# A change to a kernel

A Trainium2 kernel in raw Bass. Each change is traced through the code before it is run; then its result is given, and at the end why.

## The inputs

From the reference program:

~~~python
D_MODEL = 1024
BATCH = 1
SEQ = 512
DEPTH = 1
DEC_BATCH = 8
DEC_SEQ = 1
PAST_LEN = 4096
PAGE_SIZE = 128
GDN_HEADS = 4
GDN_DK = 128
GDN_DV = 128
CONV_W = 4
CHUNK = 64
MLA_HEADS = 4
Q_LORA = 384
KV_LORA = 256
QK_NOPE = 128
QK_ROPE = 64
V_HEAD = 128
ROPE_THETA = 10000.0
Q_BLOCK = 128
MEM_TOKENS = 256
MEM_HEADS = 4
MEM_HD = 128
D_FF = -(-8 * D_MODEL // (3 * 256)) * 256
EPS = 1e-6
GDN_QK = GDN_HEADS * GDN_DK
GDN_V = GDN_HEADS * GDN_DV
CONV_DIM = 2 * GDN_QK + GDN_V
MLA_QDIM = MLA_HEADS * (QK_NOPE + QK_ROPE)
MLA_KVDIM = MLA_HEADS * (QK_NOPE + V_HEAD)
MLA_SCALE = (QK_NOPE + QK_ROPE) ** -0.5
MEM_DIM = MEM_HEADS * MEM_HD
MIX_OUT = GDN_V + MLA_HEADS * V_HEAD
IN_SPLITS = (CONV_DIM, CONV_DIM + GDN_V, CONV_DIM + GDN_V + GDN_HEADS,
             CONV_DIM + GDN_V + 2 * GDN_HEADS, CONV_DIM + GDN_V + 2 * GDN_HEADS + Q_LORA)
IN_DIM = IN_SPLITS[-1] + KV_LORA + QK_ROPE
kernel_name = 'hybrid_gdn_mla_mem_decoder_step'
F32 = jnp.float32
~~~

The reference program's inputs, by name, type and shape:

~~~text
x_prompt: float32 [1, 512, 1024]
x_sample: float32 [8, 1, 1024]
cache_mla_ckv: float32 [1, 320, 128, 256]
cache_mla_kpe: float32 [1, 320, 128, 64]
cache_mem_k: float32 [1, 8, 256, 4, 128]
cache_mem_v: float32 [1, 8, 256, 4, 128]
state_gdn_S: float32 [1, 8, 4, 128, 128]
state_gdn_conv: float32 [1, 8, 3, 1536]
page_table: int32 [8, 32]
mem_prompt: float32 [1, 256, 1024]
norm_mix_g: float32 [1, 1024]
w_in: float32 [1, 1024, 2760]
gdn_conv_w: float32 [1, 4, 1536]
gdn_A_log: float32 [1, 4]
gdn_dt_bias: float32 [1, 4]
gdn_out_norm_g: float32 [1, 128]
mla_q_a_norm_g: float32 [1, 384]
mla_w_q_b: float32 [1, 384, 768]
mla_kv_a_norm_g: float32 [1, 256]
mla_w_kv_b: float32 [1, 256, 1024]
mla_qn_nope_g: float32 [1, 128]
mla_qn_rope_g: float32 [1, 64]
mla_kn_nope_g: float32 [1, 128]
mla_kn_rope_g: float32 [1, 64]
w_mix_out: float32 [1, 1024, 1024]
norm_mem_g: float32 [1, 1024]
mem_wq: float32 [1, 1024, 512]
mem_wk: float32 [1, 1024, 512]
mem_wv: float32 [1, 1024, 512]
mem_wo: float32 [1, 512, 1024]
mem_qn_g: float32 [1, 128]
mem_kn_g: float32 [1, 128]
norm_ffn_g: float32 [1, 1024]
ffn_w_gate: float32 [1, 1024, 2816]
ffn_w_up: float32 [1, 1024, 2816]
ffn_w_down: float32 [1, 2816, 1024]
~~~

## The kernel

This version passes the check below. Parts that the changes do not touch are left out, as marked.

~~~python
import concourse.bass as bass
from concourse import mybir
from contextlib import ExitStack
import numpy as np
F32 = mybir.dt.float32
F32R = mybir.dt.float32r
I32 = mybir.dt.int32
ALU = mybir.AluOpType
ACT = mybir.ActivationFunctionType
AX = mybir.AxisListType.X
RMAX = bass.bass_isa.ReduceOp.max
P = 128
DM = 1024
KD = DM // P
T = 512
NT = T // P
NB = 8
TA = T + NB
HALF_T = TA // 2
NTA = NT + 1
H = 4
HD = 128
# ... lines 23 to 28 left out
KL = 256
RO = 64
HALF = RO // 2
PAGES = 32
PG = 128
MEM = 256
NM = MEM // P
FF = 2816
NF = FF // P
EPS = 1e-6
NEG = -1e30
MLA_SCALE = (HD + RO) ** -0.5
MEM_SCALE = HD ** -0.5
LEVELS = 6
TAIL = 2 * H + QL + KL + RO
C_ID, C_ONE, C_CAUS, C_TRI, C_STR, C_LVL = 0, 128, 256, 384, 448, 512
C_D8 = C_LVL + 64 * LEVELS
# ... lines 46 to 52 left out
C_ALL = C_PICK + H * (NB + 1)
# ... lines 54 to 62 left out
    for at in (0, CH):
# ... lines 64 to 72 left out
        for at in (0, CH):
# ... lines 74 to 89 left out
class Steps:
    def __init__(self, eng, sem, at=0):
        self.eng, self.sem, self.n = eng, sem, at
    def __call__(self, ins):
        self.n += 1
        ins.then_inc(self.sem, 1)
        self.eng.wait_ge(self.sem, self.n)
# ... lines 97 to 103 left out
def build_in(nc, io, ctx):
    names = {}
    def sem(name):
        if name not in names:
            names[name] = nc.alloc_semaphore(name=name)
        return names[name]
# ... lines 110 to 115 left out
    bank = [ctx.enter_context(nc.psum_tensor(f"bank{i}", [P, 512], F32)) for i in range(8)]
    def b3(i, n, w, p=P, at=0):
        return bank[i][0:p, at:at + n * w].rearrange("p (n w) -> p n w", n=n)
    con = sb("con", [P, C_ALL])
    ident = con[:, C_ID:C_ID + P]
    ones = con[:, C_ONE:C_ONE + P]
# ... lines 122 to 142 left out
    def at(off, *dims, p=P):
        n = 1
        for d in dims:
            n *= d
        assert off + n <= ARENA, (off, dims)
        v = arena[0:p, off:off + n]
        if len(dims) == 2:
            v = v.rearrange("p (a b) -> p a b", a=dims[0])
        if len(dims) == 3:
            v = v.rearrange("p (a b c) -> p a b c", a=dims[0], b=dims[1])
        return v
# ... lines 154 to 157 left out
    def row(ap, p, n, w):
        return bc(ap.unsqueeze(1), p, n, w)
# ... lines 160 to 168 left out
    A_KV = 29316
# ... lines 170 to 183 left out
    convs = keep[:, 384:480].rearrange("p (c b) -> p c b", b=NB)
    gbs = keep[0:NB, 480:496].rearrange("p (a h) -> p a h", a=4)
# ... lines 186 to 189 left out
    x_t = io["x_prompt"].rearrange("o (t p) d -> (o t) p d", p=P)
    x_s = io["x_sample"].rearrange("b o d -> (b o) d")
# ... lines 192 to 201 left out
    def norm_transpose(tag, xs, gain, dst, ready, extra_sync, high, low):
# ... lines 203 to 205 left out
        ssq = small[:, 0:n]
# ... lines 207 to 264 left out
    eps = sb("eps", [P, 1])
# ... lines 266 to 321 left out
        for part, (k0, k1) in zip(h_low, ((0, K_CUT), (K_CUT, KD))):
# ... lines 323 to 330 left out
    kv = at(A_KV, NTA, KL + RO)
# ... lines 332 to 398 left out
    with nc.Block() as block:
# ... lines 400 to 548 left out
        def _(act):
# ... lines 550 to 583 left out
            def take(n):
                kind, t, a = PRODUCTS[n]
                rows = P if t < NT else NB
                act.wait_ge(s3_m, n + 1)
                nc.scalar.activation((kk if kind == "k" else vP)[0:rows, t, :], prep_bank(n)[0:rows, :], ACT.Copy).then_inc(s3_mk, 1)
                if kind == "k":
                    act.wait_ge(s3_mk, n - 2 * NTA + 1)
                    if t >= 2:
                        act.wait_ge(s3_kr, t - 1)
                    nc.scalar.activation(sq_k[t % 2], kk[:, t, :], ACT.Square).then_inc(s3_ks, 1)
            def weights_high(n):
                high, low, raw = PREP_W[n]
                for k in range(3 if n == 0 else 2):
                    dst = high[:, k, :] if n == 0 else high[:, k, :].rearrange("p (h w) -> p h w", h=H)
                    last = nc.scalar.activation(dst, raw[:, k], ACT.Copy)
                last.then_inc(s3_wh, 1)
# ... lines 600 to 659 left out
        def _(dve):
# ... lines 661 to 696 left out
            def rope(v, m, cos, sin):
                x1, x2 = v[:, :, :, 0:HALF], v[:, :, :, HALF:RO]
# ... lines 699 to 750 left out
            def sample_scores():
# ... lines 752 to 762 left out
                d8 = con[0:NB, C_D8:C_D8 + 32].rearrange("p (b h) -> p b h", b=NB)
# ... lines 764 to 859 left out
    def attention(tag, qT_of, kT_of, v_of, keys_of, scale, dst_of, rope_of=None, causal=False, base=0, beside=None, table=exp_only, outs=(5, 6)):
        items = [(h, t) for t in range(NT) for h in range(H)]
        n_items = len(items)
        prob = at(base, 3, 512)
# ... lines 864 to 867 left out
        with nc.Block() as block:
# ... lines 869 to 913 left out
            def _(act):
                table(act)
                for n in range(n_items + 3):
                    if n < n_items:
# ... lines 918 to 921 left out
                        nc.scalar.activation(prob[:, n % 3, 0:nk], bank[n % 3][:, 0:nk], ACT.Exp, bias=nbias[:, n % 3:n % 3 + 1],
                                             scale=scale, accum_out=total[:, n % 3:n % 3 + 1]).then_inc(a_exp, 1)
# ... lines 924 to 964 left out
    GROUP = 4
    BLOCK = P // GROUP
    kpage = [at(A_C + 16384 + r * 2048, PAGES // GROUP, GROUP * RO) for r in range(2)]
    c_in = [[nc.alloc_semaphore(name=f"pages_in_{r}_{g}") for g in range(PAGES // GROUP)] for r in range(2)]
    GROUPS_C = range(PAGES // GROUP)
    def load_pages(sp, i, r, groups=GROUPS_C):
# ... lines 971 to 1001 left out
    A_L = A_C + 20480
    kturn = at(A_L, 2, P)
    square = [at(A_L + 256 + n * 512, 512) for n in range(2)]
    nope = [at(A_L + 1280 + n * 128, PAGES, H) for n in range(2)]
    quads = at(A_L + 1536, KL)
    prob = at(A_L + 1792, PAGES + 1, H)
    score = at(A_L + 1924, PAGES + 1, H)
    ssq = [at(A_L + 2056 + n * 128, PAGES, H) for n in range(2)]
    pmax = at(A_L + 2312, 12)
    qpcur = [at(43176 + n * 2 * GROUP * H, 2, GROUP * H) for n in range(2)]
    block_of = at(43176 + 4 * GROUP * H, GROUP)
    A_R = A_L + 2340
    turned = [rounded(f"turned{n}", A_R + n * 512, 512) for n in range(2)]
# ... lines 1015 to 1043 left out
    al9 = sb("al9", [P, NB + 1, H])
# ... lines 1045 to 1053 left out
    class LateFeatures:
# ... lines 1055 to 1184 left out
        def step(dve, n, of):
# ... lines 1186 to 1223 left out
            if n == 5:
                hb = lambda v: v.rearrange("p (h b) -> p b h", h=H)
# ... lines 1226 to 1255 left out
            if n in (6, 7):
                half = n - 6
                dve.wait_ge(f_gp, 2 + half)
                nc.vector.tensor_tensor(dT[:, 8 * half:8 * half + 8, :], b3(7 - half, 8, CH), col(tmp2[:, 8 * half:8 * half + 8], P, 8, CH), ALU.subtract).then_inc(f_gt, 1)
# ... lines 1260 to 1267 left out
            if n == 11:
                nc.vector.tensor_tensor(dA, dA, row(con[:, C_STR:C_STR + CH], P, N2, CH), ALU.mult).then_inc(f_da, 1)
# ... lines 1270 to 1276 left out
            if c == 2 * H:
                r3 = ssml[:, 64:128].rearrange("p (c b) -> p c b", b=NB)
                dve.wait_ge(f_rs, 2 * H + 1)
                nc.vector.scalar_tensor_tensor(convs[:, 0:H, :], r3[:, 0:H, :], HD ** -0.5, convs[:, 0:H, :], ALU.mult, ALU.mult)
                nc.vector.tensor_tensor(convs[:, H:2 * H, :], r3[:, H:2 * H, :], convs[:, H:2 * H, :], ALU.mult)
    late_chain = [None]
    attention("mla", lambda h: qnT[:, h, :], lambda h: knT[:, h, :], lambda kt, h: vP[:, kt, h * HD:(h + 1) * HD],
# ... lines 1284 to 1289 stand in the diff
    p_t, p_h, p_e, p_kt, p_k, p_q, p_r, p_cur = (sem(f"page_{x}") for x in (
        "turned", "high", "taken", "rope_keys_turned", "keys", "squared", "summed", "queries"))
    p_kr = sem("page_rope_keys_read")
    w_mask, w_row, w_rowt, w_mul, w_rawd, w_highd, w_ready = (sem(f"keys_{x}") for x in (
        "row_masked", "row", "row_taken", "scaled", "turned", "high", "ready"))
    b_al, b_rs, b_mx, b_all, b_nb, b_exp, b_pv, b_qd, b_la, b_lat = (sem(f"soft_{x}") for x in (
        "lengths", "rstd", "maximum", "maximum_all", "bias", "exp", "values", "quadrants", "latent_sum", "latent"))
    g_cb, g_kv, g_pr, g_am, g_tk, g_as, g_l0, g_m, g_d, g_ks, g_o1, g_r, g_vn, g_vne, g_av, g_ss, g_rs, g_on, g_st, g_ot, g_y = (
# ... lines 1298 to 1302 left out
    CREDIT = 2
    SLOT_SOFT, SLOT_MAX, SLOT_EXP, SLOT_PV = 0, 2, 4, 6
    PV_PER = 4
# ... lines 1306 to 1312 stand in the diff
            load_pages(sp, 0, 0, GROUPS_C[1:])
            load_pages(sp, 0, 1)
            with sp.Fori(1, NB // 2) as i:
# ... lines 1316 to 1324 stand in the diff
                if taken is not None:
                    pe.wait_ge(p_e, taken)
                nc.tensor.transpose(bank[1][:, 0:P], cpage[r][:, n + 1, 0:P], ident)
                nc.tensor.transpose(bank[1][:, P:2 * P], cpage[r][:, n + 1, P:2 * P], ident).then_inc(p_t, 1)
            def turn_next(i, r, n):
                g = i * (2 * PAGES) + (r * PAGES + n)
                loads = i * (32 * GROUP) + 32 * GROUP
                if n == PAGES:
                    loads = i * (32 * GROUP) + (r + 1) * 32 * GROUP
                    r, n = 1 - r, 0
                if n % GROUP == 0:
                    pe.wait_ge(c_in[r][n // GROUP], loads)
                turn_pages(r, n, g)
            def rope_scores(b, r, g):
                pe.wait_ge(p_kt, b * (PAGES // GROUP) + g + 1)
# ... lines 1340 to 1345 left out
                last.then_inc(p_kr, 1)
# ... lines 1347 to 1453 left out
            pe.sem_inc(g_ks, 1)
            pe.wait_ge(c_in[0][0], 32 * GROUP)
            turn_pages(0, 0)
            for i in range(NB // 2):
                for r in range(2):
                    b = 2 * i + r
                    for p in range(PAGES // 2):
                        n = 2 * p
# ... lines 1462 to 1468 stand in the diff
                        if b and n == SLOT_QD + 1:
                            latent(b, 1 - r)
                        if p == B_ROW:
# ... lines 1472 to 1479 stand in the diff
            def soften(slot, m, q):
                if slot == SLOT_SOFT:
                    act.wait_ge(p_r, m * PAGES + CREDIT)
                    nc.scalar.activation(score[:, 0:PAGES, :], ssq[q][:], ACT.Ln, scale=1.0 / HD, bias=eps[:]).then_inc(sem("soft_ln"), 1)
                    act.wait_ge(sem("soft_ln"), m)
                    nc.scalar.activation(prob[:, 0:PAGES, :], score[:, 0:PAGES, :], ACT.Exp, scale=-0.5).then_inc(b_rs, 1)
                if slot == SLOT_EXP:
                    act.wait_ge(b_nb, m)
                    if m > 1:
                        act.wait_ge(b_pv, m - 1)
                    for h in range(H):
                        nc.scalar.activation(prob[:, :, h], score[:, :, h], ACT.Exp, bias=pmax[:, 8 + h:9 + h], scale=MLA_SCALE,
                                             accum_out=rsum[:, bass.ds(m, 1), h]).then_inc(b_exp, 1)
# ... lines 1493 to 1509 left out
            def take_high(g, n):
                act.wait_ge(p_t, g + 1)
                if g >= 2:
                    act.wait_ge(p_k, g - 1)
                nc.scalar.activation(turned[n % 2][:, 0:KL], bank[n % 2][:, 0:KL], ACT.Copy).then_inc(p_h, 1)
            def squares(i, r, n):
                g = i * (2 * PAGES) + (r * PAGES + n)
                act.wait_ge(p_k, g + 1)
                act.wait_ge(p_r, g + 1)
                keys = bank[2 + n % 2]
                nc.scalar.activation(square[n % 2], keys[:], ACT.Square)
                nc.scalar.activation(nope[r][:, n, :], keys[:].rearrange("p (h w) -> p h w", h=H)[:, :, 0], ACT.Copy).then_inc(p_q, 1)
            def next_keys(n, r, b):
# ... lines 1523 to 1525 left out
                if n == SLOT_HIGH:
                    act.wait_ge(w_rawd, 2 * b + 4)
                    nc.scalar.activation(w_high[1 - r][:], w_raw[1 - r].rearrange("p k w -> p (k w)"), ACT.Copy).then_inc(w_highd, 1)
            act.sem_inc(p_q, CREDIT)
            take_high(0, 0)
            take_high(1, 1)
            for i in range(NB // 2):
                for r in range(2):
# ... lines 1534 to 1540 stand in the diff
                        if b:
                            soften(n, b, 1 - r)
            soften(SLOT_SOFT, NB, 1)
            soften(SLOT_EXP, NB, 1)
        @block.gpsimd
        def _(pool):
            def soften(m):
                constant_wait(pool)
                pool.wait_ge(b_mx, m)
                nc.gpsimd.partition_all_reduce(pmax[:, 4:8], pmax[:, 0:4], P, RMAX).then_inc(b_all, 1)
            def lengths(m, q):
                refine = sem("soft_refine")
                r, t = prob[:, 0:PAGES, :], score[:, 0:PAGES, :]
                c = [nk.unsqueeze(2).broadcast_to([P, PAGES, H]) for nk in newton]
                constant_wait(pool)
                pool.wait_ge(p_r, m * PAGES + CREDIT)
                nc.gpsimd.tensor_tensor(nope[q], nope[q], row(al9[:, bass.ds(m, 1), :].rearrange("p b h -> p (b h)"), P, PAGES, H), ALU.mult)
                constant_wait(pool)
                pool.wait_ge(b_rs, m)
                nc.gpsimd.tensor_tensor(ssq[q], ssq[q], c[0], ALU.mult).then_inc(refine, 1)
                nc.gpsimd.tensor_tensor(t, r, r, ALU.mult).then_inc(refine, 1)
                constant_wait(pool)
                pool.wait_ge(refine, 5 * m - 4)
                nc.gpsimd.tensor_tensor(ssq[q], ssq[q], c[1], ALU.add).then_inc(refine, 1)
                constant_wait(pool)
                pool.wait_ge(refine, 5 * m - 2)
                nc.gpsimd.tensor_tensor(t, t, ssq[q], ALU.mult).then_inc(refine, 1)
                constant_wait(pool)
                pool.wait_ge(refine, 5 * m - 1)
                nc.gpsimd.tensor_tensor(t, t, c[2], ALU.add).then_inc(refine, 1)
                constant_wait(pool)
                pool.wait_ge(refine, 5 * m)
                nc.gpsimd.tensor_tensor(t, t, r, ALU.mult).then_inc(b_al, 1)
# ... lines 1574 to 1596 left out
            def next_keys(b, n):
# ... lines 1598 to 1600 left out
                for k in range(2):
                    nc.gpsimd.tensor_tensor(w_raw[n][:, k, :].rearrange("p (h w) -> p h w", h=H), wrow.rearrange("p (h w) -> p h w", h=H),
                                            col(qz9[:, bass.ds(b + 1, 1), k, :].rearrange("p a h -> p (a h)"), P, H, HD), ALU.mult).then_inc(w_mul, 1)
# ... lines 1604 to 1609 left out
                nc.gpsimd.tensor_tensor(w_low[n][:], w_raw[n].rearrange("p k w -> p (k w)"), w_high[n][:].bitcast(F32), ALU.subtract).then_inc(w_ready, 1)
            for i in range(NB // 2):
                for r in range(2):
# ... lines 1613 to 1615 left out
                    for k in range(2):
                        last = nc.gpsimd.tensor_tensor(qpcur[r][:, k, :].rearrange("p (n h) -> p n h", h=H), row(qparts[:, b, k, :], P, GROUP, H),
                                                       col(block_of, P, GROUP, H), ALU.mult)
                    last.then_inc(p_cur, 1)
                    nc.gpsimd.tensor_copy(cb, cv[:, :, bass.ds(b * CH, CH)]).then_inc(g_cb, 1)
                    out_norm(b)
                    if b:
                        lengths(b, 1 - r)
# ... lines 1624 to 1631 stand in the diff
                if slot == SLOT_MAX:
                    dve.wait_ge(b_al, m)
                    st = sem("soft_dve")
                    pe_ = bank[4 + q][:, 0:128].rearrange("p (n h) -> p n h", h=H)
                    nc.vector.tensor_tensor(score[:, 0:PAGES, :], nope[q], score[:, 0:PAGES, :], ALU.mult).then_inc(st, 1)
                    dve.wait_ge(st, 2 * m - 1)
                    nc.vector.tensor_tensor(score[:, 0:PAGES, :], pe_, score[:, 0:PAGES, :], ALU.add)
                    nc.vector.tensor_copy(score[:, PAGES, :], snew_of(m)).then_inc(st, 1)
                    dve.wait_ge(st, 2 * m)
                    nc.vector.tensor_reduce(pmax[:, 0:4], score.rearrange("p n h -> p h n"), AX, ALU.max).then_inc(b_mx, 1)
                if slot == SLOT_MAX + 1:
                    dve.wait_ge(b_all, m)
                    nc.vector.tensor_scalar(pmax[:, 8:12], pmax[:, 4:8], -MLA_SCALE, None, ALU.mult).then_inc(b_nb, 1)
                if slot == SLOT_QD:
                    dve.wait_ge(b_pv, m)
                    nc.vector.tensor_copy(quads, bank[4 + q][:, 0:KL]).then_inc(b_qd, 1)
                if slot == SLOT_QD + 2:
# ... lines 1649 to 1654 stand in the diff
                n = rows.stop - rows.start
                return col(v[rows, bass.ds(c * 2, 2)], n, 2, w)
            def two(v, w):
                return v.rearrange("p (j w) -> p j w", w=w)
            def gdn(n, c):
                chain = sem("gdn_dve")
                if n == 2 * B_TURN:
                    dve.wait_ge(g_pr, c + 1)
                    prod = G[1][:, 0:256].rearrange("p (j a w) -> p j a w", j=2, a=2)
                    nc.vector.tensor_tensor(amat, prod[:, :, 1, :], dA[:, bass.ds(c * 2, 2), :], ALU.mult).then_inc(chain, 1)
                    nc.vector.tensor_tensor(attn, prod[:, :, 0, :], dT[:, bass.ds(c * 2, 2), :], ALU.mult)
                    dve.wait_ge(chain, c * 5 + 1)
                    nc.vector.tensor_tensor(alev[:, 0, :, :], amat, row(con[:, C_LVL:C_LVL + CH], P, 2, CH), ALU.mult).then_inc(g_am, 1)
# ... lines 1668 to 1713 left out
                if n == 2 * B_OUT + 2:
                    dve.wait_ge(chain, c * 5 + 3)
                    for hh in range(2):
                        part = state[:, hh * 256:(hh + 1) * 256]
# ... lines 1718 to 1725 left out
            def take(g, n):
                dve.wait_ge(p_h, g + 1)
                t = turned[n % 2]
                nc.vector.tensor_tensor(t[:, KL:2 * KL], bank[n % 2][:, 0:KL], t[:, 0:KL].bitcast(F32), ALU.subtract).then_inc(p_e, 1)
            def turn_rope(b, r, n):
                if n % GROUP == 0:
                    g = n // GROUP
                    dve.wait_ge(c_in[r][g], (b // 2 + 1) * 32 * GROUP)
                    if b or g:
                        dve.wait_ge(p_kr, b * (PAGES // GROUP) + g)
                    nc.vector.transpose(kturn.rearrange("p k w -> p (k w)"), kpage[r][:, g, :].rearrange("p (q k w) -> p k q w", q=GROUP, k=2)).then_inc(p_kt, 1)
            def sum_squares(i, r, n):
                g = i * (2 * PAGES) + (r * PAGES + n)
                dve.wait_ge(p_q, g + (1 + CREDIT))
                nc.vector.tensor_reduce(ssq[r][:, n, :], square[n % 2].rearrange("p (h w) -> p h w", h=H), AX, ALU.add).then_inc(p_r, 1)
            nc.vector.memset(state[:], 0.0)
            nc.vector.tensor_reduce(block_of, ident.rearrange("p (n w) -> p n w", n=GROUP), AX, ALU.add)
            dve.sem_inc(p_r, CREDIT)
            for done in (g_st, g_rs, g_y, w_rowt, w_mask, w_row, w_ready):
                dve.sem_inc(done, 1)
            for done in (w_rawd, w_highd):
                dve.sem_inc(done, 2)
            nc.vector.memset(bank[4][:], 0.0)
            nc.vector.memset(bank[5][:], 0.0).then_inc(loop_ready, 1)
            take(0, 0)
            take(1, 1)
            for i in range(NB // 2):
# ... lines 1753 to 1789 stand in the diff
    yT_flat = yT[:].rearrange("p k n -> p (k n)")
    T_AT = [33600 + 1024 * t for t in range(NT)]
    y_high_of = [rounded(f"y_high{t}", a, KD * P)[:].rearrange("p (k n) -> p k n", k=KD) for t, a in enumerate(T_AT)]
    y_high_of.append(rounded("y_high_samples", 41792, KD * NB)[:].rearrange("p (k n) -> p k n", k=KD))
    hm_high_of = [rounded(f"rows_high{t}", a, KD * P)[:].rearrange("p (k n) -> p k n", k=KD) for t, a in enumerate(T_AT)]
    hm_high_of.append(rounded("rows_high_samples", 41856, KD * NB)[:].rearrange("p (k n) -> p k n", k=KD))
    hm_low = rounded("rows_low", A_H2, KD * TA)[:].rearrange("p (k n) -> p k n", k=KD)
# ... lines 1797 to 1809 left out
    wo = at(16528, H, DM)
    wo_low, wo_high = rounded("memory_out_low", 16528, H * DM), rounded("memory_out_high", 20624, H * DM)
    attn_lo, attn_high = yT_low[:, 0:H, :], yT_low[:, H:2 * H, :]
    A_KS, A_VS = 25300, 33492
    ks8, vs8 = at(A_KS, NB * NM, HW), at(A_VS, NB * NM, HW)
# ... lines 1815 to 1822 stand in the diff
    q_p, q_pe, q_ss, q_rs, q_n, q_t, q_te = (sem(f"memq_{x}") for x in (
        "product", "product_taken", "summed", "rstd", "normed", "turned", "turned_taken"))
# ... lines 1825 to 1844 left out
    class Project:
# ... lines 1846 to 1876 left out
        def inverse_norm(self, act, t):
            rows = P if t < NT else NB
            ssq, rstd = self.ssq[0:rows, t:t + 1], self.rstd[0:rows, t:t + 1]
# ... lines 1880 to 1882 left out
            nc.scalar.activation(ssq, ssq, ACT.Ln, scale=1.0 / DM, bias=eps[0:rows, :]).then_inc(self.chain, 1)
            act.wait_ge(self.chain, 2 * t + 2)
            nc.scalar.activation(rstd, ssq, ACT.Exp, scale=-0.5).then_inc(self.rs, 1)
# ... lines 1886 to 1891 left out
        def scale(self, dve, t):
            rows = P if t < NT else NB
            dve.wait_ge(self.rs, t + 1)
            if t >= 2:
                dve.wait_ge(self.turned, 2 * (t - 1))
            nc.vector.tensor_scalar(self.xn[0:rows, t % 2, :], x2[0:rows, t, :], self.rstd[0:rows, t:t + 1], None, ALU.mult).then_inc(self.scaled, 1)
        def evacuate(self, dve, t):
            rows = P if t < NT else NB
            for half in range(2):
                dve.wait_ge(self.turned, 2 * t + half + 1)
                nc.vector.tensor_tensor(hT2[:, 4 * half:4 * half + 4, t * P:t * P + rows], b3(6 + half, 4, P)[:, :, 0:rows],
                                        col(self.gain[:, 4 * half:4 * half + 4], P, 4, rows), ALU.mult).then_inc(self.taken, 1)
    mix = Project("mix", y_split, mix_rows, mix_part, 2 * H, g_mem, MIX_PIECES)
    M_BANK = (4, 5, 2, 3)
# ... lines 1906 to 1913 stand in the diff
            eng.wait_ge(wx_high[n], m + 1)
            (nc.vector if n == 0 else nc.gpsimd).tensor_tensor(W_LOW[n][:, c], W_RAW[n][:, c], W_HIGH[n][:, c].bitcast(F32),
                                                               ALU.subtract).then_inc(wx_split[n], 1)
# ... lines 1917 to 1931 stand in the diff
            sp.wait_ge(z6["updated"], SB)
            sp.dma_start(io["s_S"].rearrange("o b h k v -> k (o b h) v"), gst).then_inc(z6["out"], 16)
            sp.wait_ge(mix.done, 2 * NTA)
# ... lines 1935 to 1941 left out
            sp.wait_ge(m_pe, 4)
            sp.dma_start(io["p_mem_v"].rearrange("o b (t p) h w -> p (o b t) (h w)", p=P), mv).then_inc(m_out, 16)
            sp.wait_ge(z6["out"], 16)
# ... lines 1945 to 1953 stand in the diff
                    last = nc.tensor.matmul(bank[2][:, 64 + h * NB:64 + (h + 1) * NB], wvv[:, k, h * HD:(h + 1) * HD], latn[:, k, h, :], start=(k == 0), stop=(k == 1))
            last.then_inc(z6["mla"], 1)
# ... lines 1956 to 1961 stand in the diff
                    last = nc.tensor.matmul(bank[4 + m // 4 % 2][:, m % 4 * P:(m % 4 + 1) * P], kblk[:, m, :], tok6[:, 0, :], start=True, stop=True)
                last.then_inc(z6["outer"], 1)
            def queries(t):
# ... lines 1965 to 1972 left out
                for k in range(KD):
                    for m, (lo, wlo) in enumerate(THREE):
                        row_ = hm_low[:, k, t * P:t * P + rows] if lo else hm_high_of[t][:, k, :]
                        last = nc.tensor.matmul(bank[t % 2][0:rows, :], row_, eight((w3_high, w3_low)[wlo][0])[:, k, :],
                                                start=(k == 0 and m == 0), stop=(k == KD - 1 and m == 2))
                last.then_inc(q_p, 1)
# ... lines 1979 to 1994 stand in the diff
            outer(1)
            mix.products(pe, 6)
            mix.turn(pe, 0)
            outer(2)
            mix.products(pe, 7)
            mix.turn(pe, 1)
            outer(3)
# ... lines 2002 to 2008 left out
            pe.wait_ge(z6["updated"], SB)
# ... lines 2010 to 2035 left out
            for h in range(H):
# ... lines 2037 to 2039 left out
                for t in range(NTA):
                    rows = P if t < NT else NB
                    dst = bank[h % 2][:, t * P:(t + 1) * P] if t < NT else bank[2 + h % 2][:, 0:NB]
                    last = nc.tensor.transpose(dst, mq_of(t)[0:rows, h * HD:(h + 1) * HD], ident[0:rows, 0:rows])
                last.then_inc(q_t, 1)
        @block.scalar
        def _(act):
            st = Steps(act, sem("s6_act"))
            def rows_high(t):
                nc.scalar.activation(y_high_of[t], yT[:, :, t * P:t * P + (P if t < NT else NB)], ACT.Copy).then_inc(y_high, 1)
            def memory_rows_high(t):
                act.wait_ge(mix.taken, 2 * t + 2)
# ... lines 2052 to 2067 stand in the diff
            rows_high(NT)
            mix.inverse_norm(act, 1)
            act.wait_ge(mix.done, 5)
            memory_rows_high(0)
            act.wait_ge(mq_in, 16)
            weights_high(act, 2)
# ... lines 2074 to 2080 left out
            act.wait_ge(z6["out"], 16)
# ... lines 2082 to 2093 left out
            nc.scalar.activation(stats[:, 64:84], stats[:, 32:52], ACT.Exp, scale=-0.5).then_inc(q_rs, 1)
            act.wait_ge(m_ss, 1)
            st(nc.scalar.activation(stats[:, 96:104], stats[:, 88:96], ACT.Ln, scale=1.0 / HD, bias=eps[:]))
            nc.scalar.activation(stats[:, 104:112], stats[:, 96:104], ACT.Exp, scale=-0.5).then_inc(m_rs, 1)
        @block.gpsimd
        def _(pool):
            for n in range(1, 5):
                weights_low(pool, n)
# ... lines 2102 to 2112 stand in the diff
                nc.vector.tensor_tensor(yT_low[:, :, rows], yT[:, :, rows], y_high_of[t].bitcast(F32), ALU.subtract).then_inc(y_split, 1)
            def memory_rows_low(t):
# ... lines 2115 to 2152 stand in the diff
                st(nc.vector.tensor_tensor(o6, o6, s6, ALU.mult))
                nc.vector.scalar_tensor_tensor(yT[:, 0:H, T:TA], bh(o6).rearrange("p b h -> p h b"), g_out, zS[:, :, T:TA], ALU.mult, ALU.mult).then_inc(z6["mixed"], 1)
            def update(r):
                dve.wait_ge(z6["outer"], r + 1)
                for m in range(8 * r, 8 * r + 8):
                    nc.vector.scalar_tensor_tensor(gst[:, m, :], gst[:, m, :], bcg[:, 1, m:m + 1], bank[4 + m // 4 % 2][:, m % 4 * P:(m % 4 + 1) * P],
                                                   ALU.mult, ALU.add).then_inc(z6["updated"], 1)
            def take_queries(t):
# ... lines 2161 to 2167 left out
                return nc.vector.tensor_reduce(stats[:, t * H:(t + 1) * H], mq_sq, AX, ALU.add)
            rows_low(1)
            dve.wait_ge(x_back, 16 * NTA)
            mix.add(dve, 0)
            rows_low(2)
# ... lines 2173 to 2179 stand in the diff
            rows_low(NT)
            update(0)
            mix.scale(dve, 0)
            mix.add(dve, 5)
            update(1)
            mix.scale(dve, 1)
# ... lines 2186 to 2202 left out
            dve.wait_ge(z6["prompt_out"], 16)
# ... lines 2204 to 2214 left out
            for t in range(2, NTA):
                ins = take_queries(t)
# ... lines 2217 to 2306 left out
    with nc.Block() as block:
# ... lines 2308 to 2314 left out
        def _(pe):
            def spread(b):
# ... lines 2317 to 2373 left out
        def _(dve):
# ... lines 2375 to 2380 left out
            d8 = con[0:NB, C_D8:C_D8 + SB].rearrange("p (b h) -> p b h", b=NB)
# ... lines 2382 to 2389 left out
            def score(b):
                dve.wait_ge(v_b, b + 1)
                for m in range(NM):
                    ins = nc.vector.tensor_tensor(prod[:, m, :], bank[2 + b % 2][:], ks8[:, b * NM + m, :], ALU.mult)
# ... lines 2394 to 2398 left out
            for n in range(2 * NT):
# ... lines 2400 to 2410 left out
                if n + 2 == NB:
                    dve.wait_ge(v_all, 1)
                    for m in range(NM):
                        ins = nc.vector.tensor_tensor(s4[:, :, m, :], s4[:, :, m, :], rd3, ALU.subtract)
# ... lines 2415 to 2420 left out
            for m in range(NM):
                ins = nc.vector.tensor_tensor(s4[:, :, m, :], s4[:, :, m, :], rd3, ALU.mult)
# ... lines 2423 to 2428 left out
            for g in range(2):
                dve.wait_ge(v_ot, g + 1)
                for h in range(H):
                    ins = nc.vector.tensor_copy(yT[:, h, T + 4 * g:T + 4 * g + 4].unsqueeze(2),
# ... lines 2433 to 2445 left out
    EARLY_Y, EARLY_Z = 2 * H, H
    EARLY = EARLY_Y + EARLY_Z
# ... lines 2448 to 2564 left out
    def inner(low, k, cols):
        if low:
            return act_low[:, k * TA + cols.start:k * TA + cols.stop]
        part, first = (0, 0) if k < EARLY_Y else (1, EARLY_Y) if k < EARLY else (2, EARLY)
# ... lines 2569 to 2694 left out
def kernel(**inputs):
# ... lines 2696 to 2700 left out
    arrays, io = {}, {}
    for name, value in list(inputs.items()) + [("constants", constant_table(PAGES * PG))]:
        a = _np.ascontiguousarray(value)
        arrays[f"in_{name}"] = a
        io[name] = nc.dram_tensor(f"in_{name}", a.shape, _mybir.dt.from_np(a.dtype), kind="ExternalInput").ap()
    for name, shape in OUTS.items():
        io[name] = nc.dram_tensor(f"out_{name}", shape, F32, kind="ExternalOutput").ap()
# ... lines 2708 to 2710 left out
~~~

## The check

Each version is built for the chip and then run in the instruction-level simulator with its race detector on. The run must end, and the outputs must be finite and agree with the reference within bounds. A version can fail by a data race, a semaphore race, a deadlock, NaN or inf, wrong values, a read of memory that it has not written, or a refusal by the build. The simulator fills memory that was never written with NaN and refuses most reads of bytes that still belong to an earlier tile.

## Change 1, to the kernel above

~~~diff
--- before.py
+++ after.py
@@ -1284,6 +1284,24 @@
               lambda t: t + 1, MLA_SCALE, lambda h, t: yT[:, H + h, t * P:(t + 1) * P],
               rope_of=lambda h: (qpT[h], kpT), causal=True, base=12352, beside=LateFeatures, table=log_exp, outs=(5,))
     recycle()
+    A_X2, A_H2 = 0, 5120
+    x2 = at(A_X2, NTA, DM)
+    SB = NB * H
+    gst = at(20600, SB, HD)
+    m6 = 28800
+    bcg = at(m6, 2, SB)
+    dia = at(m6 + 64, 2, SB, p=NB)
+    kq = at(m6 + 128, 2, SB)
+    dT6 = at(m6 + 192, SB)
+    o6 = at(m6 + 480, SB)
+    s6 = at(m6 + 512, SB)
+    kdq = at(m6 + 640, SB)
+    MIX_AT, MIXH_AT = (12400, 16496), (29504, 37696)
+    mix_raw = [at(a, KD, 512) for a in MIX_AT]
+    x_back, st_in = nc.alloc_semaphore(name="x_back"), nc.alloc_semaphore(name="states_in")
+    wm_in = [[nc.alloc_semaphore(name=f"w_mix_in{a}_{c}") for c in range(n)] for a, n in ((0, 4), (1, 1))]
+    s_in, s_bc, s_kv, s_delta, s_x1, s_x2, s_x3 = (sem(f"tail_{x}") for x in (
+        "sample_inputs", "spread", "states_read", "delta", "maxima_turned", "maximum", "maximum_spread"))
     loop_ready = sem("loop_ready")
     def constant_wait(eng):
         eng.wait_ge(loop_ready, 1)
@@ -1306,7 +1324,10 @@
     PV_PARTS = -(-(PAGES + 1) // PV_PER)
     SLOT_QD = SLOT_PV + PV_PARTS
     B_TURN, B_FIRST, B_LEVEL, B_STATE, B_VNEW, B_OUT, B_TURN_OUT = 0, 1, 2, 10, 12, 13, 15
-    B_ROW, SLOT_HIGH = 9, 25
+    B_ROW, SLOT_HIGH, SLOT_SAMPLES = 9, 25, 27
+    KV_PARTS = (range(0, 14), range(14, 19), range(19, NB * H))
+    def g_of(b, n):
+        return b * PAGES + n
     with nc.Block() as block:
         @block.sync
         def _(sp):
@@ -1316,9 +1337,41 @@
                 for r in range(2):
                     sp.wait_ge(b_pv, 2 * i + (r - 1))
                     load_pages(sp, i, r)
-            sp.sem_inc(c_in[0][0], 32 * GROUP)
+            sp.wait_ge(g_cb, NB)
+            for t in range(NT):
+                sp.dma_start(x2[:, t, :], x_t[t, :, :]).then_inc(x_back, 16)
+            sp.dma_start(x2[0:NB, NT, :], x_s).then_inc(x_back, 16)
+            sp.wait_ge(b_pv, NB - 1)
+            sp.dma_start(gst, io["state_gdn_S"].rearrange("o b h k v -> k (o b h) v")).then_inc(st_in, 16)
+            w_mix = io["w_mix_out"].rearrange("o (k p) n -> p (o k) n", p=P)
+            sp.wait_ge(b_pv, NB)
+            for c in range(4):
+                sp.dma_start(mix_raw[0][:, 2 * c:2 * c + 2, :], w_mix[:, 2 * c:2 * c + 2, 0:512]).then_inc(wm_in[0][c], 16)
+            sp.dma_start(mix_raw[1], w_mix[:, :, 512:1024]).then_inc(wm_in[1][0], 16)
         @block.tensor
         def _(pe):
+            def sample_states(part):
+                if part == 0:
+                    pe.wait_ge(p_e, NB * PAGES)
+                    pe.wait_ge(s_in, 1)
+                    nc.tensor.matmul(bank[0][:, 0:2 * SB], ones[0:NB, :], dia.rearrange("p a c -> p (a c)"), start=True, stop=True)
+                    nc.tensor.matmul(bank[0][:, 2 * SB:3 * SB], ones, kdq, start=True, stop=True).then_inc(s_bc, 1)
+                    pe.wait_ge(st_in, 16)
+                for n in KV_PARTS[part]:
+                    last = nc.tensor.matmul(bank[4][:, 2 * n:2 * n + 2], gst[:, n, :], kq[:, :, n], start=True, stop=True)
+                if part == len(KV_PARTS) - 1:
+                    last.then_inc(s_kv, 1)
+            def maximum_turned():
+                pe.wait_ge(b_mx, NB)
+                nc.tensor.transpose(bank[1][0:H, 0:P], pmax[:, 0:4], ident).then_inc(s_x1, 1)
+            def maximum_spread():
+                pe.wait_ge(s_x2, 1)
+                nc.tensor.matmul(bank[1][:, P:P + H], ones[0:H, :], quads[0:H, 0:H], start=True, stop=True).then_inc(s_x3, 1)
+            def sample_turns():
+                pe.wait_ge(p_q, NB * PAGES + CREDIT)
+                pe.wait_ge(s_delta, 1)
+                nc.tensor.transpose(bank[3][0:SB, 0:P], dT6, ident)
+                nc.tensor.transpose(bank[3][0:SB, P:2 * P], kq[:, 0, :], ident)
             def turn_pages(r, n, taken=None):
                 nc.tensor.transpose(bank[0][:, 0:P], cpage[r][:, n, 0:P], ident)
                 nc.tensor.transpose(bank[0][:, P:2 * P], cpage[r][:, n, P:2 * P], ident).then_inc(p_t, 1)
@@ -1462,7 +1515,8 @@
                         page_products(i, r, n)
                         if n % GROUP == 2:
                             rope_scores(b, r, n // GROUP)
-                        turn_next(i, r, n + 2)
+                        if g_of(b, n + 2) < NB * PAGES:
+                            turn_next(i, r, n + 2)
                         for part in (n - SLOT_PV, n - SLOT_PV + 1):
                             if b and 0 <= part < PV_PARTS:
                                 values(b, 1 - r, part)
@@ -1472,8 +1526,14 @@
                             keys_row(b, 1 - r)
                         gdn(p, b)
                         page_products(i, r, n + 1)
+            sample_states(0)
+            maximum_turned()
+            sample_states(1)
+            maximum_spread()
+            sample_states(2)
             for part in range(PV_PARTS):
                 values(NB, 1, part)
+            sample_turns()
             latent(NB, 1)
         @block.scalar
         def _(act):
@@ -1534,7 +1594,8 @@
                     b = 2 * i + r
                     for n in range(PAGES):
                         g = i * (2 * PAGES) + (r * PAGES + n)
-                        take_high(g + 2, n)
+                        if g + 2 < NB * PAGES:
+                            take_high(g + 2, n)
                         squares(i, r, n)
                         gdn(n, b)
                         next_keys(n, r, b)
@@ -1624,8 +1685,6 @@
                         soften(b)
                     next_keys(b, 1 - r)
             out_norm(NB)
-            lengths(NB, 1)
-            soften(NB)
         @block.vector
         def _(dve):
             def soften(slot, m, q):
@@ -1649,6 +1708,56 @@
                     dve.wait_ge(b_la, m)
                     nc.vector.tensor_copy(lat[:, :, :, bass.ds(m, 1)].rearrange("p k h b -> p k (h b)"),
                                           bank[4 + q][:, KL:KL + 2 * H].rearrange("p (k h) -> p k h", k=2)).then_inc(b_lat, 1)
+            def bh(v):
+                return v.rearrange("p (b h) -> p b h", b=NB)
+            def hb(v):
+                return v.rearrange("p h b -> p b h")
+            def sample_inputs():
+                st = Steps(dve, sem("tail_inputs"))
+                d8 = con[0:NB, C_D8:C_D8 + SB].rearrange("p (b h) -> p b h", b=NB)
+                dve.wait_ge(p_kt, (NB - 1) * (PAGES // GROUP) + 3)
+                nc.vector.tensor_copy(bh(kq[:, 1, :]), hb(convs[:, 0:H, :]))
+                st(nc.vector.tensor_copy(bh(kq[:, 0, :]), hb(convs[:, H:2 * H, :])))
+                nc.vector.tensor_tensor(kdq, kq[:, 0, :], kq[:, 1, :], ALU.mult)
+                for a in range(2):
+                    last = nc.vector.tensor_tensor(bh(dia[:, a, :]), d8, row(gbs[:, a, :], NB, NB, H), ALU.mult)
+                last.then_inc(s_in, 1)
+            def last_maximum(m, q):
+                st = Steps(dve, sem("tail_maximum"))
+                r, t, u = prob[:, 0:PAGES, :], score[:, 0:PAGES, :], ssq[1 - q][:]
+                pe_ = bank[4 + q][:, 0:128].rearrange("p (n h) -> p n h", h=H)
+                dve.wait_ge(p_r, m * PAGES + CREDIT)
+                st(nc.vector.tensor_scalar(u, ssq[q][:], -0.5 / HD, -0.5 * EPS, ALU.mult, ALU.add))
+                st(nc.vector.tensor_tensor(nope[q], nope[q], row(al9[:, bass.ds(m, 1), :].rearrange("p b h -> p (b h)"), P, PAGES, H), ALU.mult))
+                dve.wait_ge(b_rs, m)
+                st(nc.vector.tensor_tensor(t, r, r, ALU.mult))
+                st(nc.vector.tensor_tensor(t, t, u, ALU.mult))
+                st(nc.vector.scalar_tensor_tensor(t, t, 1.5, r, ALU.add, ALU.mult))
+                st(nc.vector.tensor_tensor(t, nope[q], t, ALU.mult))
+                dve.wait_ge(p_kr, m * (PAGES // GROUP))
+                nc.vector.tensor_tensor(t, pe_, t, ALU.add)
+                st(nc.vector.tensor_copy(score[:, PAGES, :], snew_of(m)))
+                nc.vector.tensor_reduce(pmax[:, 0:4], score.rearrange("p n h -> p h n"), AX, ALU.max).then_inc(b_mx, 1)
+                dve.wait_ge(s_x1, 1)
+                st(nc.vector.tensor_reduce(pmax[0:H, 4:5], bank[1][0:H, 0:P], AX, ALU.max))
+                nc.vector.tensor_scalar(quads[0:H, 0:H], ident[0:H, 0:H], pmax[0:H, 4:5], None, ALU.mult).then_inc(s_x2, 1)
+                dve.wait_ge(s_x3, 1)
+                nc.vector.tensor_scalar(pmax[:, 8:12], bank[1][:, P:P + H], -MLA_SCALE, None, ALU.mult).then_inc(b_nb, 1)
+            def sample_delta():
+                st = Steps(dve, sem("tail_delta"))
+                dve.wait_ge(s_bc, 1)
+                st(nc.vector.tensor_copy(bcg.rearrange("p a c -> p (a c)"), bank[0][:, 0:2 * SB]))
+                st(nc.vector.tensor_copy(kdq, bank[0][:, 2 * SB:3 * SB]))
+                dve.wait_ge(s_kv, 1)
+                sk = bank[4][:, 0:2 * SB].rearrange("p (n a) -> p a n", a=2)
+                st(nc.vector.tensor_tensor(dT6, sk[:, 0, :], bcg[:, 1, :], ALU.mult))
+                st(nc.vector.tensor_tensor(bh(dT6), hb(convs[:, 2 * H:3 * H, :]), bh(dT6), ALU.subtract))
+                st(nc.vector.tensor_tensor(o6, sk[:, 1, :], bcg[:, 1, :], ALU.mult))
+                nc.vector.tensor_tensor(dT6, dT6, bcg[:, 0, :], ALU.mult).then_inc(s_delta, 1)
+                dve.wait_ge(s_delta, 1)
+                st(nc.vector.tensor_tensor(s6, dT6, kdq, ALU.mult))
+                st(nc.vector.tensor_tensor(o6, o6, s6, ALU.add))
+                nc.vector.tensor_tensor(s6, o6, o6, ALU.mult)
             def snew_of(m):
                 return snew9[:, bass.ds(m, 1), :].rearrange("p b h -> p (b h)")
             def per_token(v, c, rows=slice(0, P), w=HD):
@@ -1753,37 +1862,26 @@
                 for r in range(2):
                     b = 2 * i + r
                     for n in range(PAGES):
-                        take(i * (2 * PAGES) + (r * PAGES + n + 2), n)
+                        if g_of(b, n + 2) < NB * PAGES:
+                            take(g_of(b, n + 2), n)
                         turn_rope(b, r, n)
                         sum_squares(i, r, n)
                         gdn(n, b)
                         if b:
                             soften(n, b, 1 - r)
-            soften(SLOT_MAX, NB, 1)
-            soften(SLOT_MAX + 1, NB, 1)
+                        if b == NB - 1 and n == SLOT_SAMPLES:
+                            sample_inputs()
+            last_maximum(NB, 1)
+            sample_delta()
             soften(SLOT_QD, NB, 1)
             soften(SLOT_QD + 2, NB, 1)
     recycle()
-    A_X2, A_H2 = 0, 5120
-    x2 = at(A_X2, NTA, DM)
     hT2 = at(A_H2, KD, TA)
-    SB = NB * H
-    gst = at(20600, SB, HD)
     kblk = at(24704, SB, HD, p=SB)
-    m6 = 28800
-    bcg = at(m6, 2, SB)
-    dia = at(m6 + 64, 2, SB, p=NB)
-    kq = at(m6 + 128, 2, SB)
-    dT6 = at(m6 + 192, SB)
     tok6 = at(m6 + 224, 2, HD, p=SB)
-    o6 = at(m6 + 480, SB)
-    s6 = at(m6 + 512, SB)
     den6 = at(m6 + 544, SB)
     latn = at(m6 + 576, 2, H, NB)
-    kdq = at(m6 + 640, SB)
     HW = H * HD
-    MIX_AT, MIXH_AT = (12400, 16496), (29504, 37696)
-    mix_raw = [at(a, KD, 512) for a in MIX_AT]
     mix_low = [rounded(f"mix_low{n}", a, KD * 512) for n, a in enumerate(MIX_AT)]
     mix_high = [rounded(f"mix_high{n}", a, KD * 512) for n, a in enumerate(MIXH_AT)]
     yT_low = nc.alloc_sbuf_tensor_at("y_low", [P, 2 * H * TA], F32R, offset=yT_base)[:].rearrange("p (k n) -> p k n", k=2 * H)
@@ -1815,8 +1913,7 @@
     def mq_of(t):
         return mq4[:, t, :] if t < NT else mq_samples
     mem_in, mw_in, mq_in, wo_in = sem("memory_in"), [sem(f"memory_weights_in{n}") for n in range(2)], sem("w_memory_q_in"), sem("w_memory_out_in")
-    x_back, st_in, wm_in = sem("x_back"), sem("states_in"), [sem(f"w_mix_in{a}") for a in range(2)]
-    z6 = {n: sem(f"s6_{n}") for n in ("spread", "spread_done", "kv", "delta", "turned", "blocks", "outer", "updated", "o2", "o_sq",
+    z6 = {n: sem(f"s6_{n}") for n in ("blocks", "outer", "updated", "o_sq",
                                       "o_rs", "denominators", "latent", "mla", "mixed", "prompt_out", "out")}
     m_t, m_eh, m_e, m_p, m_pe, m_ss, m_rs, m_k, m_kt, m_out = (sem(f"memory_{x}") for x in (
         "turned", "turned_high", "turned_taken", "product", "product_taken", "summed", "rstd", "keys", "keys_turned", "out"))
@@ -1906,8 +2003,10 @@
     W_RAW = [x.rearrange("p k n -> p (k n)") for x in (mix_raw[0], mix_raw[1], wmq, wmk, wmv)]
     W_HIGH, W_LOW = mix_high + w3_high, mix_low + w3_low
     W_CHUNKS = [slice(c * 1024, (c + 1) * 1024) for c in range(4)]
-    def weights_high(act, n):
-        for c in W_CHUNKS:
+    def weights_high(act, n, landed=None):
+        for m, c in enumerate(W_CHUNKS):
+            if landed:
+                act.wait_ge(landed[m], 16)
             nc.scalar.activation(W_HIGH[n][:, c], W_RAW[n][:, c], ACT.Copy).then_inc(wx_high[n], 1)
     def weights_low(eng, n):
         for m, c in enumerate(W_CHUNKS):
@@ -1917,15 +2016,8 @@
     with nc.Block() as block:
         @block.sync
         def _(sp):
-            w_mix = io["w_mix_out"].rearrange("o (k p) n -> p (o k) n", p=P)
             def weights(dst, name, n):
                 return sp.dma_start(dst, io[name].rearrange("o (k p) n -> p (o k) n", p=P)).then_inc(n, 16)
-            sp.dma_start(mix_raw[0], w_mix[:, :, 0:512]).then_inc(wm_in[0], 16)
-            for t in range(NT):
-                sp.dma_start(x2[:, t, :], x_t[t, :, :]).then_inc(x_back, 16)
-            sp.dma_start(x2[0:NB, NT, :], x_s).then_inc(x_back, 16)
-            sp.dma_start(mix_raw[1], w_mix[:, :, 512:1024]).then_inc(wm_in[1], 16)
-            sp.dma_start(gst, io["state_gdn_S"].rearrange("o b h k v -> k (o b h) v")).then_inc(st_in, 16)
             sp.dma_start(io["p_S"].rearrange("o b h k v -> k (o b h) v"), state.rearrange("p (h w) -> p h w", h=H)).then_inc(z6["prompt_out"], 16)
             sp.wait_ge(mix.done, MIX_PIECES.index((NT, 0)) + 1)
             weights(wmq, "mem_wq", mq_in)
@@ -1945,9 +2037,7 @@
         @block.tensor
         def _(pe):
             nc.tensor.matmul(bank[2][:, 0:SB], ones, rsum[:, 1:NB + 1, :].rearrange("p b h -> p (b h)"), start=True, stop=True).then_inc(z6["denominators"], 1)
-            pe.wait_ge(z6["spread"], 1)
-            nc.tensor.matmul(bank[3][:, 0:2 * SB], ones[0:NB, :], dia.rearrange("p a c -> p (a c)"), start=True, stop=True)
-            nc.tensor.matmul(bank[3][:, 2 * SB:3 * SB], ones, kdq, start=True, stop=True).then_inc(z6["spread_done"], 1)
+            nc.tensor.matmul(bank[4][:, 0:SB], ones, s6, start=True, stop=True).then_inc(z6["o_sq"], 1)
             pe.wait_ge(z6["latent"], 1)
             for h in range(H):
                 for k in range(2):
@@ -1956,6 +2046,7 @@
             def outer(r):
                 if r == 0:
                     pe.wait_ge(z6["blocks"], 1)
+                    pe.wait_ge(z6["o_rs"], 1)
                 else:
                     pe.wait_ge(z6["updated"], 8 * r)
                 for m in range(8 * r, 8 * r + 8):
@@ -1979,16 +2070,7 @@
             mix.products(pe, 0, wx_split[0])
             mix.products(pe, 1)
             mix.products(pe, 2)
-            pe.wait_ge(st_in, 16)
-            for n in range(SB):
-                last = nc.tensor.matmul(bank[4][:, 2 * n:2 * n + 2], gst[:, n, :], kq[:, :, n], start=True, stop=True)
-            last.then_inc(z6["kv"], 1)
             mix.products(pe, 3)
-            pe.wait_ge(z6["delta"], 1)
-            nc.tensor.transpose(bank[3][0:SB, 0:P], dT6, ident)
-            nc.tensor.transpose(bank[3][0:SB, P:2 * P], kq[:, 0, :], ident).then_inc(z6["turned"], 1)
-            pe.wait_ge(z6["o2"], 1)
-            nc.tensor.matmul(bank[2][:, 128:128 + SB], ones, s6, start=True, stop=True).then_inc(z6["o_sq"], 1)
             mix.products(pe, 4, wx_split[1])
             outer(0)
             mix.products(pe, 5)
@@ -2052,16 +2134,15 @@
                 nc.scalar.activation(hm_high_of[t], hT2[:, :, t * P:t * P + (P if t < NT else NB)], ACT.Copy).then_inc(hm_high, 1)
             log_exp(act)
             rows_high(0)
-            act.wait_ge(wm_in[0], 16)
-            weights_high(act, 0)
+            weights_high(act, 0, wm_in[0])
             rows_high(1)
             act.wait_ge(z6["mla"], 1)
             rows_high(2)
             rows_high(3)
-            act.wait_ge(wm_in[1], 16)
+            act.wait_ge(wm_in[1][0], 16)
             weights_high(act, 1)
             act.wait_ge(z6["o_sq"], 1)
-            st(nc.scalar.activation(s6, bank[2][:, 128:128 + SB], ACT.Ln, scale=1.0 / HD, bias=eps[:]))
+            st(nc.scalar.activation(s6, bank[4][:, 0:SB], ACT.Ln, scale=1.0 / HD, bias=eps[:]))
             nc.scalar.activation(s6, s6, ACT.Exp, scale=-0.5).then_inc(z6["o_rs"], 1)
             mix.inverse_norm(act, 0)
             act.wait_ge(z6["mixed"], 1)
@@ -2102,11 +2183,8 @@
         @block.vector
         def _(dve):
             st = Steps(dve, sem("s6_dve"))
-            d8 = con[0:NB, C_D8:C_D8 + SB].rearrange("p (b h) -> p b h", b=NB)
             def bh(v):
                 return v.rearrange("p (b h) -> p b h", b=NB)
-            def hb(v):
-                return v.rearrange("p h b -> p b h")
             def rows_low(t):
                 rows = slice(t * P, t * P + (P if t < NT else NB))
                 dve.wait_ge(y_high, t + 1)
@@ -2115,38 +2193,16 @@
                 rows = slice(t * P, t * P + (P if t < NT else NB))
                 dve.wait_ge(hm_high, t + 1)
                 nc.vector.tensor_tensor(hm_low[:, :, rows], hT2[:, :, rows], hm_high_of[t].bitcast(F32), ALU.subtract).then_inc(hm_split, 1)
-            nc.vector.tensor_copy(bh(kq[:, 1, :]), hb(convs[:, 0:H, :]))
-            st(nc.vector.tensor_copy(bh(kq[:, 0, :]), hb(convs[:, H:2 * H, :])))
-            nc.vector.tensor_tensor(kdq, kq[:, 0, :], kq[:, 1, :], ALU.mult)
-            for a in range(2):
-                ins = nc.vector.tensor_tensor(bh(dia[:, a, :]), d8, row(gbs[:, a, :], NB, NB, H), ALU.mult)
-            ins.then_inc(z6["spread"], 1)
             dve.wait_ge(z6["denominators"], 1)
             st(nc.vector.reciprocal(den6, bank[2][:, 0:SB]))
             for k in range(2):
                 ins = nc.vector.tensor_tensor(latn[:, k, :, :], lat[:, k, :, 1:NB + 1], bh(den6).rearrange("p b h -> p h b"), ALU.mult)
             ins.then_inc(z6["latent"], 1)
-            dve.wait_ge(z6["spread_done"], 1)
-            st(nc.vector.tensor_copy(bcg.rearrange("p a c -> p (a c)"), bank[3][:, 0:2 * SB]))
-            st(nc.vector.tensor_copy(kdq, bank[3][:, 2 * SB:3 * SB]))
             rows_low(0)
             dve.wait_ge(z6["mla"], 1)
             nc.vector.tensor_copy(yT[:, H:2 * H, T:TA], bank[2][:, 64:64 + SB].rearrange("p (h b) -> p h b", h=H))
             weights_low(dve, 0)
-            def delta():
-                dve.wait_ge(z6["kv"], 1)
-                sk = bank[4][:, 0:2 * SB].rearrange("p (n a) -> p a n", a=2)
-                st(nc.vector.tensor_tensor(dT6, sk[:, 0, :], bcg[:, 1, :], ALU.mult))
-                st(nc.vector.tensor_tensor(bh(dT6), hb(convs[:, 2 * H:3 * H, :]), bh(dT6), ALU.subtract))
-                st(nc.vector.tensor_tensor(o6, sk[:, 1, :], bcg[:, 1, :], ALU.mult))
-                ins = nc.vector.tensor_tensor(dT6, dT6, bcg[:, 0, :], ALU.mult)
-                ins.then_inc(z6["delta"], 1)
-                dve.wait_ge(z6["delta"], 1)
-                st(nc.vector.tensor_tensor(s6, dT6, kdq, ALU.mult))
-                st(nc.vector.tensor_tensor(o6, o6, s6, ALU.add))
-                nc.vector.tensor_tensor(s6, o6, o6, ALU.mult).then_inc(z6["o2"], 1)
             def blocks():
-                dve.wait_ge(z6["turned"], 1)
                 st(nc.vector.tensor_copy(tok6.rearrange("p a c -> p (a c)"), bank[3][0:SB, 0:2 * P]))
                 nc.vector.tensor_tensor(kblk, row(tok6[:, 1, :], SB, SB, HD), col(con[0:SB, C_D32:C_D32 + SB], SB, SB, HD), ALU.mult).then_inc(z6["blocks"], 1)
                 dve.wait_ge(z6["o_rs"], 1)
@@ -2173,7 +2229,6 @@
             rows_low(3)
             mix.add(dve, 1)
             mix.add(dve, 2)
-            delta()
             mix.add(dve, 3)
             blocks()
             mix.add(dve, 4)
~~~

### Trace

1. Hunks in order.
- Addresses and names (x2, gst, m6 group, mix_raw, x_back, st_in, wm_in, tail_*) move ahead of the page block.
- Constants SLOT_SAMPLES=27, KV_PARTS and g_of are added.
- Sync drops a dummy increment of c_in[0][0] and loads x2, gst and mix_raw in the page block.
- PE guards turn_next and adds sample_states (banks 0, 4), maximum_turned/spread (bank 1) and sample_turns (bank 3).
- ACT guards take_high. Pool loses lengths(NB,1) and soften(NB).
- DVE gains sample_inputs, last_maximum and sample_delta, and guards take.
- The next block loses these pieces, puts the squared sum in bank 4, splits the mix_raw[0] wait in four, and makes outer(0) wait on o_rs.

2. Guards. Pages number 8*32 = 256. At b=0, n=0, PE turns pages 2 and 3; ACT and DVE take page 2. At b=7, n=28, PE turns 254 and 255. At n=30 g_of is 256, so PE skips; takes stop at n=29. p_t, p_h and p_e each total 256. Nothing now waits for the removed c_in[0][0] value, because turn_next for pages 256 and 257 is gone.

3. Does PE overwrite bank 0 or 1 too soon? `pe.wait_ge(p_e, NB * PAGES)` needs 256, and take(255) itself waits for p_h 256, so both readers are finished. s_in comes after n=27. Closed.

4. Is bank 4 free at sample_states? Its last softmax user is m=7, q=0; PE's keys_row(7, 0) and ACT's read of it follow at n=18. PV_PARTS is 9, SLOT_QD is 15, and DVE reads the latent sum at slot 17. take(255) is issued on DVE at n=29, after that read in its strict queue. The p_e wait covers it. values(NB,1) uses the other bank of the pair, bank 5. Closed.

5. Last maximum. ACT at SLOT_SOFT waits p_r >= 258; the total is 2+256 = 258. It writes Ln into score and Exp into prob, then b_rs=8. DVE first writes u into ssq[0] and scales nope[1]. ssq[0] was last used by Pool for m=7, ordered by b_al=7, which DVE took at SLOT_MAX. ACT's Ln reads ssq[1], which DVE only reads. score is overwritten after b_rs 8. p_kr reaches 8*8=64, the value asked. Closed.

6. Is the arithmetic the same? u = -0.5*(ssq/HD+EPS), t = r*r*u, then (t+1.5)*r: the Newton step for a reciprocal square root. nope*al9 multiplies it and pe_ is added. The unfenced add is followed on DVE by a copy whose completion is awaited before the reduction, so the queue has an intervening op and a wait. Closed.

7. Maximum across partitions. PE transposes pmax[:,0:4] to bank[1][0:4,0:128]; DVE reduces to pmax[0:4,4:5], writes diagonal quads and increments s_x2. PE spreads with ones[0:4] into bank 1 columns 128:132 and increments s_x3; DVE writes pmax[:,8:12] and b_nb=8. quads had been read by latent(7), covered by b_la at slot 17, and is rewritten for m=8 after s_x3. Different engines touch bank 1 only in turn. All operands start at partition 0. Closed.

8. Deadlock search. st_in needs b_pv 7, from values(7) in iteration b=7, before sample_states. PE then waits b_mx 8, s_x2, then b_exp inside values; ACT needs b_nb 8, from s_x3. sample_turns waits p_q 258 (2+256) and s_delta; DVE reaches it from s_bc and s_kv, both already issued. latent follows b_qd, after b_pv 8. No cycle.

9. sample_delta. DVE reads bank 0 after s_bc and bank 4 after s_kv, when PE no longer writes them. Final s6 and bank 3 have no increment; their readers are in the next Block. Engines meet at the block boundary and then PE reads s6. Closed on the block change.

10. Next block. `bank[4][:, 0:SB]` holds the squared sum until ACT's Ln. outer(0) writes bank 4, and the new `pe.wait_ge(z6["o_rs"], 1)` stands before it. Do mix products use bank 4? Their banks are in left-out lines; the old code kept kv there across product 3, and M_BANK belongs to the following memory projection by its name. ACT reaches o_rs through wm_in, mla and o_sq, none depending on outer. bank 3 is read by blocks before any printed rewrite.

11. Arena overlap. x2 takes 0..5120 after g_cb 8; mix_raw takes 12400..20592 after b_pv 8; gst takes 20600..24696 after b_pv 7; m6 starts at 28800 and ends at 29472 with kdq. b_pv 7 frees the r=0 latent pages, not r=1. Does gst lie in r=0? A_C and the order of cpage are left out.

12. An inference: sample_inputs waits p_kt for three rope groups of b=7. 3*256 = 768 columns of kpage[1], at A_C+18432, would hold m6's 672 if A_C is between 10272 and 10368. Then pages span about 10300..26700, and gst sits in the upper half. It is safe if the upper half is cpage[0], a race with b=7's PE reads if it is cpage[1]. The printed lines do not settle which, and the wait values look matched to real buffers. This is the main open risk.

13. Semaphores. x_back, st_in and wm_in are allocated directly, outside sem()'s names, so a recycle of those names need not touch them while DMAs are in flight. Each wm_in[0][c] reaches 16 from one DMA; x_back reaches 16*5 and is waited at that full value. The four ACT chunk waits match columns 1024 each = two k slices of 512. Closed.

14. Weighing: counts, banks, arithmetic and waits all close. The riskiest new access is the gst DMA during b=7, guarded by `sp.wait_ge(b_pv, NB - 1)`, which suffices if gst lies over the r=0 pages. The forecast is a pass, with a data race as the alternative.

Verdict before the run: it passes the check (chance of passing: 68 in 100).

### Result

The version failed with a data race.

~~~text
PsumBankConflict: PSUM bank conflict (core 0): DVE READ(bank1) and the earlier PE WRITE(bank1) both use PSUM bank 1, partitions 0-31, and nothing orders them: the earlier instruction is PE instruction #4682 and engine DVE is only synchronized with PE instructions through #4676.
Prior Instruction I-10441 :  PE Matmult wait:S[tail_maximum]>=1 out=[dt.float32@bank1_set+128:[[512, 128], [1, 4]]] in=[dt.float32@arena_set+32516:[[43296, 4], [1, 4]], dt.float32@con_set+128:[[1392, 4], [1, 128]]] start_tensor_calc=True stop_tensor_calc=True tile_size=(32, 128) tile_position=(0, 0)  update:S[tail_maximum_spread]++1
Current Instruction I-14854 : DVE TensorReduce wait:S[tail_maxima_turned]>=1 out=[dt.float32@arena_set+33296:[[43296, 4], [1, 1]]] in=[dt.float32@bank1_set:[[512, 4], [1, 128]]] op=AluOpType.max axis=AxisListType.X  update:S[tail_maximum]++1
~~~

## Trying a fix

The earlier instruction, the PE matmul of maximum_spread, writes bank 1 with S[tail_maximum]>=1 as its wait; the current one, the DVE reduction, reads bank 1 and increments that same semaphore. `sem(name)` returns one semaphore per name, so `s_x2` and `Steps(dve, sem("tail_maximum"))` in last_maximum are the same. Its first step, which writes u, already satisfies `pe.wait_ge(s_x2, 1)`, before the transposed maxima are reduced or quads is written. The `Steps` line set this off. sample_delta repeats it: `s_delta` is also its step semaphore, so sample_turns may start early, and the increment meant for PE puts later step waits one short. The handshakes need semaphores of their own. Counting steps on tail_inputs, with its one step and then eight, supplies that without allocating another.

~~~diff
--- before.py
+++ after.py
@@ -1724,5 +1724,5 @@
                 last.then_inc(s_in, 1)
             def last_maximum(m, q):
-                st = Steps(dve, sem("tail_maximum"))
+                st = Steps(dve, sem("tail_inputs"), 1)
                 r, t, u = prob[:, 0:PAGES, :], score[:, 0:PAGES, :], ssq[1 - q][:]
                 pe_ = bank[4 + q][:, 0:128].rearrange("p (n h) -> p n h", h=H)
@@ -1745,5 +1745,5 @@
                 nc.vector.tensor_scalar(pmax[:, 8:12], bank[1][:, P:P + H], -MLA_SCALE, None, ALU.mult).then_inc(b_nb, 1)
             def sample_delta():
-                st = Steps(dve, sem("tail_delta"))
+                st = Steps(dve, sem("tail_inputs"), 9)
                 dve.wait_ge(s_bc, 1)
                 st(nc.vector.tensor_copy(bcg.rearrange("p a c -> p (a c)"), bank[0][:, 0:2 * SB]))
~~~

s_x2 and s_delta now rise once each, at the quads write and the finished dT6, so PE cannot enter bank 1 or read dT6 early. The new risk is the count: one step in sample_inputs and eight in last_maximum give starts 1 and 9; all increments come from DVE, and each is awaited. No cycle appears among the tail waits. The mix_raw loads, bank 3 and the next block's left-out bank uses could still hide a second fault. Chance of passing: 83 in 100.

The patched version passed the check.

The run confirms that the reported race is gone and that nothing else fails the check; it was not run on a chip. The patch cures the fault, in `sample_delta` too, which no run tested alone. The starts 1 and 9 fit one step and then eight. It gives up no overlap, but a step added in `sample_inputs` or `last_maximum` would require new starts.

## Why change 1 failed

The rule is in `sem`: a repeated string returns the same semaphore. Before the change, the maximum went through Pool under `b_all`, and the step counter "s6_dve" differed from "s6_delta". The Trainium skill's PSUM page says that a TensorE write and a VectorE read in one bank and quadrant at once collide even at disjoint columns, so a chip can be harmed too (not run); a stale `quads` would give a wrong bias.

The trace in hindsight. Step 7 went wrong: it says that DVE "writes diagonal quads and increments s_x2", and concludes "Different engines touch bank 1 only in turn", which is false. It took `s_x2` to have a single increment and never compared its string with the one given to `Steps`. The printed `if name not in names`, the `tail_{x}` list with "delta" and "maximum", and the two `Steps` lines show the clash.

Step 9 repeats it: "dT6 is complete before s_delta" is false, because the wait passes at the first step. After five steps and the explicit increment the shared semaphore stands at 6, so the sixth step's wait for 6 passes without its own completion too. Step 8's chain of waits and step 14's "all close" rest on the same belief. Step 13 looked at semaphore names but only for those allocated outside `sem`.

Step 12 named a possible overlap of `gst` with pages still in use. The patched version has the same placement and waits, and its run reported nothing there. The step's range for A_C does not hold: the message puts `quads` at 32516, which makes A_C 10500, so `kpage[1]` starts at 28932 and the first 132 columns from `m6` lie in `kpage[0]`.

To carry over. When a change adds semaphores through a helper that caches by name, write out every full string, prefixes expanded, and check that no step counter shares one with a handshake another engine waits on.
